# A change to a kernel

A Trainium2 kernel in raw Bass. Each change is traced through the code before it is run; then its result is given, and at the end why.

## The inputs

From the reference program:

~~~python
D_MODEL = 1024
BATCH = 1
SEQ = 512
DEPTH = 2
CHUNK = 64
HEAD_DIM = 64
NORM_EPS = 1e-6
D_RWKV = D_MODEL // 2
N_RWKV_HEADS = D_RWKV // HEAD_DIM
D_CONV = D_MODEL // 2
CONV_WIDTH = 31
LORA_DECAY = 64
LORA_ICLR = 64
LORA_GATE = 128
GN_EPS = 1e-5 * HEAD_DIM
CONV_LN_EPS = 1e-5
COLS_RWKV = 3 * D_RWKV + LORA_DECAY + LORA_ICLR + LORA_GATE
COLS_A = COLS_RWKV + 2 * D_CONV
N_FOX_HEADS = D_MODEL // HEAD_DIM
D_FOX = N_FOX_HEADS * HEAD_DIM
COLS_C = 4 * D_FOX + N_FOX_HEADS
Q_BLOCK = 128
D_FF = 2816
N_A_LAYERS = (DEPTH + 1) // 2
N_C_LAYERS = DEPTH // 2
GRID_W = 64
ROPE_THETA = 10000.0
EPS = 1e-6
MLA_HEADS = 6
MLA_NOPE = 64
MLA_ROPE = 32
MLA_V = 64
MLA_Q_RANK = 256
MLA_KV_RANK = 128
GQA_HEADS = 6
GQA_KV_HEADS = 2
GQA_DIM = 64
GMLP_GROUPS = 4
GMLP_DIM = 64
GMLP_CHUNK = 128
W_A = MLA_HEADS * MLA_V
W_B = GQA_HEADS * GQA_DIM
W_C = GMLP_GROUPS * GMLP_DIM
D_MIX = W_A + W_B + W_C
D_IN = 1568
MEM_TOKENS = 256
MEM_HEADS = 4
MEM_DIM = 128
CONV_W = 3
def setup_inputs(seed=0):
    out = dict(first_inputs(seed))
    for name, value in second_inputs(seed + 1).items():
        if name != "x":
            out[name + "_2"] = value
    return out
def setup_inputs(seed=0):
    import zlib
    import numpy as np
    out = dict(_drawn_inputs(seed))
    spreads = {}
    factors = {'a_lnx_g': 5.072,
     'c_q_norm_g': 7.198,
     'c_k_norm_g': 7.938,
     'mla_q_norm_2': 8.0,
     'gqa_q_norm_2': 8.0,
     'gqa_k_norm_2': 8.0,
     'gmlp_v_norm_2': 5.163,
     'gmlp_b_s_2': 5.412,
     'mem_x_norm_2': 8.0,
     'mem_kv_norm_2': 8.0,
     'ffn_conv_b_2': 8.0}
    for name, (base, spread) in spreads.items():
        noise = np.random.default_rng([zlib.crc32(name.encode()), seed]).standard_normal(out[name].shape)
        drawn = base * np.exp(spread * noise) if base else spread * noise
        out[name] = __import__('jax').numpy.asarray(drawn.astype(out[name].dtype))
    for name, factor in factors.items():
        out[name] = (out[name] * factor).astype(out[name].dtype)
    return out
~~~

## The kernel

This version passes the check below. Parts that the changes do not touch are left out, as marked.

~~~python
from contextlib import ExitStack
import numpy as np
import concourse.bass as bass
from concourse import mybir
ALU = mybir.AluOpType
ACT = mybir.ActivationFunctionType
AX = mybir.AxisListType
F32 = mybir.dt.float32
F32R = mybir.dt.float32r
P128 = 128
T = 512
TT = T // P128
D = 1024
DT = D // P128
FF = 2816
FT = FF // P128
HD = 64
# ... lines 18 to 21 left out
CONVW = 31
# ... lines 23 to 55 left out
def build(nc, dram, out, phases, final=True):
    ctx = ExitStack()
    with ctx:
# ... lines 59 to 66 left out
        H = sb("H", [128, DT, T])
        SC = sb("SC", [128, DT, T])
        HID = sb("HID", [128, FT, T])
# ... lines 70 to 72 left out
        WK = sb("WK", [128, 38, T])
        RS = sb("RS", [128, 2, T])
        VEC = sb("VEC", [128, NVEC])
        VH = sb("VH", [128, 96])
        OMU = sb("OMU", [128, 18])
        CON = sb("CON", [128, NCON])
        ST = sb("ST", [128, 3, 64])
        AS = sb("AS", [128, 4, 8])
        NRM = sb("NRM", [128, 2, TT])
        PST = sb("PST", [128, 2, TT])
        PS = ctx.enter_context(nc.psum_tensor("PS", [128, 8, 512], F32))
# ... lines 84 to 87 left out
        def S(name):
            if name not in sems:
                sems[name] = ctx.enter_context(nc.semaphore(name))
            return sems[name]
        def vec(name, i, n=1):
            o = VEC_OFF[name]
            return VEC[:, o + i:o + i + n] if isinstance(i, int) else VEC[:, bass.ds(i + o, n)]
        def con(name):
            return CON[:, CON_OFF[name]:CON_OFF[name] + dict(CON_SPEC)[name]]
        ident, ones, blk = con("ident"), con("ones"), con("blk")
# ... lines 98 to 102 left out
        for kind, idx in phases:
# ... lines 104 to 166 left out
                pe.wait_ge(S("panel_out"), p.P - 1)
        def bank(slot, i=0):
            return PS[:, 4 * slot + i, :]
        def feature_hi(pe, p, s_, hi, ks, first, i=0, n=T, fresh=None):
# ... lines 171 to 186 stand in the diff
            feature_hi(pe, p, s_, hi, ks, first, i, n, fresh)
            feature_lo(pe, p, s_, lo, ks, last, i, n, fresh)
        def two_tiles(pe, p):
            pe_bank(pe, p)
            for i in range(2):
                feature_piece(pe, p, i, h_hi, h_lo, range(DT), True, True, i)
        def first_tiles(pe, p, n, tiles):
            pe_bank(pe, p)
            pe.wait_ge(S("w_lo"), p.N + tiles)
            for k in range(DT):
                w = slice(128 * k, 128 * k + 128)
# ... lines 198 to 203 left out
            for i in range(tiles):
                feature_lo(pe, p, i, h_lo, range(DT), True, i, fresh=h_fresh(n))
                if i == 0:
                    norm_spread(pe, p, n)
        def first_tokens(pe, p, n, pieces, cols):
            pe_bank(pe, p)
            def part(s_, last_part):
# ... lines 211 to 240 left out
        def token_piece(pe, p, s_, hi, lo, ks, cols, first, last, tiles=TT):
# ... lines 242 to 265 left out
        def norm_square(act, pos, k):
            wait_x(act, pos, k)
            if pos < len(plan):
                gain = input_gain(*plan[pos][:2])
                nc.scalar.activation(WK_R[:, XHI + k, :], X[:, k, :], ACT.Copy, scale=gain(k)).then_inc(S("norm_hi"), 1)
            nc.scalar.activation(SC[:, k, :], X[:, k, :], ACT.Square).then_inc(S("norm_squares"), 1)
# ... lines 272 to 298 left out
        def running(dve, name, at, squares, sq_at, d):
            if 0 < d < DT - 1:
                dve.wait_ge(S(squares), sq_at + d + 1)
                if d > 1:
                    dve.wait_ge(S(name), at + d - 1)
                nc.vector.tensor_tensor(SC[:, 0, :], SC[:, 0, :], SC[:, d, :], ALU.add).then_inc(S(name), 1)
        def early(pos):
            return pos > 0 and plan[pos - 1][0] in ("mixb", "mem", "ffnc")
        def norm_act(act, pos, n, P0):
# ... lines 308 to 314 left out
            nc.scalar.activation(NRM[:, 0, :], PS[:, 4 * (1 - P0 % 2) + 3, 0:T:128], ACT.Sqrt, bias=eps[:, 0:1], scale=1.0 / D).then_inc(S("norm_root"), 1)
# ... lines 316 to 321 left out
        def norm_recip(dve, n):
            dve.wait_ge(S("norm_root"), n + 1)
            nc.vector.reciprocal(NRM[:, 1, :], NRM[:, 0, :]).then_inc(S("norm_recip"), 1)
# ... lines 325 to 337 left out
        def h_hi_t(k, t):
            return WK_R[:, XHI + k, 128 * t:128 * t + 128]
        def h_lo_t(k, t):
# ... lines 341 to 346 stand in the diff
            P0, N0, _, per = where
            return Panel(P0 + d, N0 + d * per, d, P0 + d, N0 + d * per, (N0 + d * per) // 2)
        def out_product(pe, kind, p, hi, lo, fresh, between=None):
            pe_bank(pe, p)
            ks = out_pieces(kind)
            for s_, k in enumerate(ks):
                f = fresh if p.is_first() else None
                feature_hi(pe, p, s_, hi, k, s_ == 0, fresh=f)
                if between and s_ == len(ks) - 1:
                    between()
                feature_lo(pe, p, s_, lo, k, s_ == len(ks) - 1, fresh=f)
        def out_done(eng, p, kind):
            eng.wait_ge(S("piece_done"), p.N + len(out_pieces(kind)))
        def post_pe(pe, kind, where, m, hi, lo, fresh):
            last = out_panel(where, DT - 1)
            sums = 4 * last.slot + 1
            def early_sums():
                pe.wait_ge(S("post_running"), (DT - 2) * (m + 1))
                token_sums(pe, sums, 0, True, False)
            for d in range(DT):
                out_product(pe, kind, out_panel(where, d), hi, lo, fresh, early_sums if d == DT - 1 else None)
            pe.wait_ge(S("post_squares"), DT * (m + 1))
            token_sums(pe, sums, DT - 1, False, True).then_inc(S("post_sum"), 1)
# ... lines 370 to 373 left out
        def want_sqrt(act, n):
            if n > 0:
                act.wait_ge(S("table_wanted"), n)
            nc.scalar.activation(eps[:, 4:5], eps[:, 1:2], ACT.Sqrt).then_inc(S("table_wanted"), 1)
        def post_act(act, kind, where, m, pos, gain):
            n = len(out_pieces(kind))
            for d in range(DT):
# ... lines 381 to 386 left out
                nc.scalar.activation(SC[:, d, :], bank(p.slot), ACT.Square).then_inc(S("post_squares"), 1)
                if d < DT - 1:
                    nc.scalar.activation(F[:, d, :], bank(p.slot), ACT.Copy, scale=gain(d)).then_inc(S("panel_out"), 1)
                ahead(split_hi, act, p, n - 1)
            act.wait_ge(S("post_sum"), m + 1)
            nc.scalar.activation(PST[:, 0, :], PS[:, 4 * p.slot + 1, 0:T:128], ACT.Sqrt, bias=eps[:, 0:1], scale=1.0 / D).then_inc(S("post_root"), 1)
            nc.scalar.activation(F[:, DT - 1, :], bank(p.slot), ACT.Copy, scale=gain(DT - 1)).then_inc(S("panel_out"), 1)
        def post_dve(dve, kind, where, m):
# ... lines 395 to 403 left out
            nc.vector.reciprocal(PST[:, 1, :], PST[:, 0, :]).then_inc(S("post_recip"), 1)
            ahead(split_lo, dve, p, last)
            dve.wait_ge(S("post_spread"), m + 1)
            def add(k):
                dve.wait_ge(S("post_scaled"), DT * m + k + 1)
                nc.vector.tensor_tensor(X[:, k, :], X[:, k, :], F[:, k, :], ALU.add).then_inc(S("x_post"), 1)
# ... lines 410 to 415 left out
        def res_pe(pe, kind, where, hi, lo, fresh):
            for d in range(DT):
                out_product(pe, kind, out_panel(where, d), hi, lo, fresh)
# ... lines 419 to 433 left out
        def res_dve(dve, kind, where, after):
            for d in range(DT):
                p, last = out_panel(where, d), len(out_pieces(kind)) - 1
                for s_ in range(last):
                    ahead(split_lo, dve, p, s_)
                out_done(dve, p, kind)
                nc.vector.tensor_tensor(X[:, d, :], X[:, d, :], bank(p.slot), ALU.add).then_inc(S("panel_out"), 1)
# ... lines 441 to 453 stand in the diff
            load_pieces(sp, group(b, "ffn", 1), lambda e, s_: dram["ffn_dn"][idx, e, :, PIECE * s_:min(PIECE * s_ + PIECE, FT * 128)])
        def ffn_pe(pe, n, b):
            g = group(b, "ffn", 0)
# ... lines 457 to 496 left out
        eps = sb("eps", [128, 5])
        cones = CON[:, CON_OFF["ones"]:CON_OFF["ones"] + 1].to_broadcast([128, T])
        mods = {}
        env = dict(nc=nc, S=S, X=X, H=H, SC=SC, HID=HID, WK=WK, WK_R=WK_R, SC_R=SC_R, H_LO=H_LO, HID_LO=HID_LO, XHI=XHI, RS=RS, VEC=VEC, VH=VH, OMU=OMU,
# ... lines 501 to 505 left out
                   parts_act=parts_act, parts_dve=parts_dve, sb=sb, cones=cones, token_spread=token_spread,
                   out_panel=out_panel, out_product=out_product)
        for kind, maker in makers().items():
# ... lines 509 to 516 left out
        def _(sp):
            sp.dma_start(VEC[:], dram["vec"]).then_inc(S("vec_loaded"), 16)
# ... lines 519 to 538 left out
        def _(pool):
            for i, v in enumerate((EPS, 1.0, GN_EPS, LN_EPS)):
                nc.gpsimd.memset(eps[:, i:i + 1], v).then_inc(S("eps_set"), 1)
# ... lines 542 to 564 left out
        def _(dve):
            dve.wait_ge(S("vec_loaded"), 16)
            nc.vector.tensor_scalar(VH[:], vec("ng", 0, 96), 0.5, None, ALU.mult).then_inc(S("half_gains"), 1)
            nc.vector.tensor_scalar(OMU[:, 0:14], vec("mu", 0, 14), -1.0, 1.0, ALU.mult, ALU.add).then_inc(S("one_minus"), 1)
            nc.vector.tensor_scalar(OMU[:, 14:18], vec("k_a", 0, 4), -1.0, 1.0, ALU.mult, ALU.add).then_inc(S("one_minus"), 1)
# ... lines 570 to 593 left out
        def _(pe):
            pe.wait_ge(S("const_loaded"), 16)
            for pos, (kind, idx, n, b) in enumerate(plan):
# ... lines 597 to 605 left out
                hi0 = mods[kind]["hi0"]
                hi, lo = lambda k: WK_R[:, hi0 + k, :], lambda k: H_LO[:, k, :]
                fresh = "mix_hi", "mix_lo", b["mix"]
# ... lines 609 to 624 left out
        self.slot = P0 % 2
# ... lines 626 to 631 left out
class Steps:
    def __init__(self, eng, sem, at=0):
# ... lines 634 to 637 left out
    def done(self, *instructions):
        for i in instructions:
            self.sig(i)
        self.eng.wait_ge(self.sem, self.n)
def attention(env, spec):
    S, PS, AS, nc, ident = env["S"], env["PS"], env["AS"], env["nc"], env["ident"]
# ... lines 644 to 715 left out
def pair_attention(env, spec):
    S, PS, AS, nc, ident = env["S"], env["PS"], env["AS"], env["nc"], env["ident"]
# ... lines 718 to 829 left out
def turning(env, name, nf, src, rows=None, banks=(7, 3)):
    S, PS, ident = env["S"], env["PS"], env["ident"]
# ... lines 832 to 845 left out
def make_ffnc(env):
    S, PS, HID, SC, H, vec, nc = (env[k] for k in ("S", "PS", "HID", "SC", "H", "vec", "nc"))
    bank, panels = env["bank"], env["panels"]
# ... lines 849 to 861 left out
    def act(act, idx, n, b):
        WK_R = env["WK_R"]
        def one(p, first=False, last=False):
            e = p.e
            for part in range(2):
# ... lines 867 to 874 left out
                nc.scalar.activation(SC[:, 4 * p.slot + part, :], SC[:, 4 * p.slot + 2 + part, :], ACT.Identity,
                                     bias=vec("fcb", idx * 2 * FT + part * FT + e),
                                     scale=vec("fcw", (idx * 3 + 1) * 2 * FT + part * FT + e)).then_inc(S("centre_tap"), 1)
# ... lines 878 to 917 left out
def make_mem(env):
    S, PS, SC, WK, H, vec, nc, flat = (env[k] for k in ("S", "PS", "SC", "WK", "H", "vec", "nc", "flat"))
    bank, ones, eps = env["bank"], env["ones"], env["eps"]
# ... lines 921 to 928 left out
    HI0 = 0
# ... lines 930 to 1040 left out
def make_mixc(env):
    S, PS, SC, HID, WK, H, ST, vec, nc, flat = (env[k] for k in ("S", "PS", "SC", "HID", "WK", "H", "ST", "vec", "nc", "flat"))
    bank, eps, con = env["bank"], env["eps"], env["con"]
# ... lines 1044 to 1050 left out
    HI0 = 8
# ... lines 1052 to 1058 left out
        both = [(2 * g + i, slice(HD * i, HD * i + HD), 32 * i + 2 * g + i) for i in range(2)]
# ... lines 1060 to 1124 left out
    def act(act, idx, n, b):
# ... lines 1126 to 1153 left out
        st = Steps(act, S("fox_act"))
        act.wait_ge(S("panel_out"), P + 13)
        st.done(nc.scalar.activation(tmp, logf, ACT.Abs))
        st.done(nc.scalar.activation(tmp, tmp, ACT.Exp, scale=-1.0))
        st.sig(nc.scalar.activation(tmp, tmp, ACT.Ln, bias=eps[:, 1:2]))
        def placed(fs):
            for f in fs:
                act.wait_ge(S("fox_turned"), f + 1)
                o, scale = (k_hi(f), vec("ckg", 0)) if f < DT else (q_hi[:, f - DT, :], qg)
# ... lines 1163 to 1183 left out
    def dve(dve, idx, n, b):
        st = Steps(dve, S("fox_dve"))
        st.done(nc.vector.tensor_scalar(qg, vec("cqg", 0), HD ** -0.5, None, ALU.mult))
        g = env["group"](b, "mixc", 0)
        tt, stt = nc.vector.tensor_tensor, nc.vector.scalar_tensor_tensor
# ... lines 1189 to 1191 left out
        def sums(i):
# ... lines 1193 to 1215 left out
        def low(fs):
            for f in fs:
                dve.wait_ge(S("fox_hi"), f + 1)
                o, hi, scale = (k_lo[:, f, :], k_hi(f), vec("ckg", 0)) if f < DT else (q_lo[:, f - DT, :], q_hi[:, f - DT, :], qg)
# ... lines 1220 to 1249 left out
def make_mixb(env):
    S, PS, SC, HID, WK, H, RS, vec, nc, flat = (env[k] for k in ("S", "PS", "SC", "HID", "WK", "H", "RS", "vec", "nc", "flat"))
    WK_R, HID_LO, H_LO = env["WK_R"], env["HID_LO"], env["H_LO"]
    eps, con, ones, ident = env["eps"], env["con"], env["ones"], env["ident"]
    tt, ts, stt = nc.vector.tensor_tensor, nc.vector.tensor_scalar, nc.vector.scalar_tensor_tensor
    HI0 = 10
# ... lines 1256 to 1485 left out
    def act(act, idx, n, b):
# ... lines 1487 to 1539 left out
        st = Steps(act, S("hyb_act"), 2 * n)
# ... lines 1541 to 1551 left out
        for f in range(16):
# ... lines 1553 to 1556 left out
            if f == 14:
                act.wait_ge(S("gmlp_sum"), n + 1)
                nc.scalar.activation(MST[:, 1, 0:4], PS[:, A + 2, 0:T:128], ACT.Sqrt, bias=eps[:, 0:1],
                                     scale=1.0 / 256).then_inc(S("gmlp_root"), 1)
            act.wait_ge(S("heads_turned"), 16 * n + f + 1)
            copy(head_hi(f), PS[0:head_rows(f), head_bank(b, f), :], head_scale(f)).then_inc(S("heads_hi"), 1)
        def squared(g):
            act.wait_ge(*((S("at_out"), b["unit"] + TT * (g + 1)) if g < NG - 1 else (S("at_pv"), b["unit"] + TT * NG)))
            nc.scalar.activation(SQO[:, g, :], PS[:, 6 + g % 2, :], ACT.Square).then_inc(S("hyb_o_squares"), 1)
        def beside(u):
            if u == 3:
                act.wait_ge(S("gmlp_normed"), 2 * (n + 1))
                for k in (6, 7):
                    copy(WK_R[:, HI0 + k, :], H[:, k, :]).then_inc(S("mix_hi"), 1)
        att["act"](act, b["unit"], squared, beside)
        act.wait_ge(S("hyb_o_sums"), n + 1)
        nc.scalar.activation(MST[:, 1, 44:52].rearrange("p (i t) -> p i t", i=2), PS[:, 2:4, 0:T:128], ACT.Sqrt, bias=eps[:, 0:1],
                             scale=1.0 / 384).then_inc(S("hyb_o_root"), 1)
        for j in range(6):
            act.wait_ge(S("hyb_o_placed"), 6 * n + j + 1)
            copy(WK_R[:, HI0 + ORDER[2 + j], :], H[:, ORDER[2 + j], :]).then_inc(S("mix_hi"), 1)
    def dve(dve, idx, n, b):
        A, B = halves(b)
        st = Steps(dve, S("hyb_dve"), STEPS * n)
# ... lines 1581 to 1657 left out
        for f in range(16):
            if f == 6:
                for gp in range(2):
                    dve.wait_ge(S("spatial"), 2 * n + gp + 1)
                    stt(out=mixed[gp].rearrange("p (t c) -> p t c", t=TT), in0=PS[:, A + gp, :].rearrange("p (t c) -> p t c", t=TT),
                        scalar=vec("vn", 2 * idx + gp), in1=bs[:, gp, :].unsqueeze(1).to_broadcast([128, TT, 128]),
                        op0=ALU.mult, op1=ALU.add).then_inc(S("mixed_scaled"), 1)
                dve.wait_ge(S("mixed_scaled"), 2 * (n + 1))
                dve.wait_ge(S("hyb_act"), 2 * (n + 1))
                for gp in range(2):
                    tt(U[:, gp, :], U[:, gp, :], mixed[gp], ALU.mult).then_inc(S("gmlp_y"), 1)
# ... lines 1669 to 1673 left out
        nc.vector.reciprocal(MST[:, 0, 0:4], MST[:, 1, 0:4]).then_inc(S("gmlp_recip"), 1)
        def beside(u):
# ... lines 1676 to 1681 left out
            if u == 4:
                for j, k in enumerate((6, 7)):
                    dve.wait_ge(S("mix_hi"), b["mix"] + j + 1)
                    tt(H_LO[:, k, :], H[:, k, :], WK_R[:, HI0 + k, :].bitcast(F32), ALU.subtract).then_inc(S("mix_lo"), 1)
# ... lines 1686 to 1690 left out
        nc.vector.reciprocal(MST[:, 0, 44:52], MST[:, 1, 44:52]).then_inc(S("hyb_o_recip"), 1)
        dve.wait_ge(S("at_out"), b["unit"] + att["n"])
        for j in range(7):
# ... lines 1694 to 1698 left out
            if j >= 1:
                k = ORDER[1 + j]
                dve.wait_ge(S("mix_hi"), b["mix"] + j + 2)
                tt(H_LO[:, k, :], H[:, k, :], WK_R[:, HI0 + k, :].bitcast(F32), ALU.subtract).then_inc(S("mix_lo"), 1)
    return dict(sp=sp, pool=pool, pe=pe, act=act, dve=dve, hi0=HI0, out_pe=out_pe)
def make_mixa(env):
    S, PS, SC, HID, WK, H, RS, ST, vec, nc, flat = (env[k] for k in ("S", "PS", "SC", "HID", "WK", "H", "RS", "ST", "vec", "nc", "flat"))
    eps, con, ones, blk, ident, bank, OMU = (env[k] for k in ("eps", "con", "ones", "blk", "ident", "bank", "OMU"))
# ... lines 1707 to 1710 left out
    PAD = CONVW - 1
    glu = flat(WK, 0, 4 * (T + PAD)).rearrange("p (f t) -> p f t", f=4)
    acc, csq = WK[:, 5:9, :], WK[:, 0:4, :]
    sg, cum, A_, G_ = WK[:, 9:13, :], WK[:, 13:17, :], WK[:, 17:21, :], WK[:, 21:25, :]
    updn, gup, kkn = SC[:, 2, :], SC[:, 3, :], WK[:, 25:29, :]
    e_in, e_inv, bonus = acc, cum, cum
# ... lines 1717 to 1719 left out
    sums, recips = ST[:, 0, 0:32], ST[:, 1, 0:32]
    Vt, At, Bt, Kt = WK[:, 30:34, :], H[:, 0:4, :], WK[:, 34:38, :], H[:, 4:8, :]
# ... lines 1722 to 1724 left out
    NV, Z, W = WK[:, 25:29, :], WK[:, 17:21, :], SC[:, 4:8, :]
    state4 = lambda r, a, n: flat(r, a, 256 * n).rearrange("p (c h v) -> p c h v", c=n, h=NHP)
    E2 = [state4(H, 0, 8), state4(SC, 0, 8)]
    F2 = [state4(WK, 9, 8), state4(HID, 4, 8)]
    S2 = [state4(WK, 25, 8), state4(HID, 18, 6)]
    steps = [flat(RS, 0, 256).rearrange("p (h v) -> p h v", h=NHP), RS[:, 0, 256:512].rearrange("p (h v) -> p h v", h=NHP)]
    y = WK[:, 34:38, :]
# ... lines 1732 to 1737 stand in the diff
        return 16 * (h % 2) + 4 * q + h // 2
    def panel(b, i):
        P0, N0, _, _ = env["group"](b, "mixa", 0)
        return Panel(P0 + i, N0 + i, i, P0 + i, N0 + i, (N0 + i) // 2)
    def sp(sp, idx, n, b):
        load, group = env["load_pieces"], env["group"]
        for i, e in enumerate(ORDER):
# ... lines 1745 to 1747 left out
        load(sp, group(b, "mixa", 1), lambda e, s_: env["dram"]["a_out"][e])
    def pool(pool, idx, n, b):
        pool.wait_ge(S("norm_sum"), b["norm"] + 1)
        pool.dma_start(SC[:, 2:4, :], env["dram"]["a_lora"].rearrange("p (a c) -> p a c", a=2)).then_inc(S("lora_loaded"), 16)
        nc.gpsimd.memset(glu[:, :, 0:PAD], 0.0).then_inc(S("pool_set"), 1)
        pool.wait_ge(S("glu_made"), 4)
# ... lines 1754 to 1759 stand in the diff
            f, o = k % 4, PS[:, LORA[k % 2], :]
            c = slice(128 * f, 128 * f + 128)
            if k >= 2:
                pe.wait_ge(S("lora_copied"), k - 1)
            if k < 8:
                rows = slice(64 * (k // 4), 64 * (k // 4) + 64)
# ... lines 1766 to 1769 left out
        def head_sums(f, o, src, sem):
            for t in range(TT):
                mm = pe.matmul(PS[:, o, 128 * t:128 * t + 128], src[:, f, 128 * t:128 * t + 128], blk, start=(t == 0), stop=(t == TT - 1))
            mm.then_inc(S(sem), 1)
        def head_spread(f, o, sem):
            for t in range(TT):
                for par in range(2):
                    i = 8 * f + 2 * t + par
                    mm = pe.matmul(PS[64 * par:64 * par + 64, o, 128 * t:128 * t + 128], recips[:, i:i + 1].to_broadcast([128, 64]), ident,
                                   start=True, stop=True)
            mm.then_inc(S(sem), 1)
# ... lines 1781 to 1797 left out
        for i in range(22):
# ... lines 1799 to 1804 left out
            if i == 5:
                for f in range(4):
                    pe.wait_ge(S("head_squares"), f + 1)
# ... lines 1808 to 1811 left out
            if i == 8:
                pe.wait_ge(S("head_recips"), 1)
# ... lines 1814 to 1820 left out
            if i == 16:
                pe.wait_ge(S("factors_made"), 12)
                gram(0, (3, 5))
            if i == 19:
                pe.wait_ge(S("lora_copied"), 12)
                for f in range(4):
                    pe.wait_ge(S("factors_made"), 16 + f + 1)
                    pe.matmul(PS[:, BB[f], :], blk, SC[:, 4 + f, :], start=True, stop=True).then_inc(S("kk_sums"), 1)
        pe.wait_ge(S("panel_out"), P + 22)
        pe.wait_ge(S("factors_made"), 28)
        gram(1, (0, 4))
        pe.wait_ge(S("mats_masked"), 2)
        pe.wait_ge(S("factors_made"), 32)
# ... lines 1834 to 1837 left out
        pe.wait_ge(S("factors_made"), 36)
# ... lines 1839 to 1878 left out
        outer(0, BB, [(W, Bt)]).then_inc(S("ef_done"), 1)
        pe.wait_ge(S("wy_copied"), 12)
        outer(0, BA, [(Kt, Vt), (Bt, Z)]).then_inc(S("ef_done"), 1)
        pe.wait_ge(S("ef_copied"), 4)
        outer(1, BB, [(W, Bt)]).then_inc(S("ef_done"), 1)
        pe.wait_ge(S("ef_copied"), 8)
        outer(1, BA, [(Kt, Vt), (Bt, Z)]).then_inc(S("ef_done"), 1)
        rounds = [0]
        def tokens(banks, l, r_, first, last):
            for x in range(4):
                if rounds[0]:
                    pe.wait_ge(S("round_done"), rounds[0])
                for q in range(TT):
                    for par in range(2):
                        for j in range(4):
                            hp = (x + j) % 4
                            h, r, o = 2 * hp + par, slice(C * j, C * j + C), 128 * q + C * j
# ... lines 1896 to 1900 left out
        tokens(BB, W, Qt, True, True)
        pe.wait_ge(S("ef_copied"), 16)
        pe.wait_ge(S("factors_made"), 40)
        tokens(BB, Vt, Gt, True, False)
        tokens(BB, Z, Qt, False, False)
        for c in range(1, NCH):
            ts = slice(C * c, C * c + C)
            if c > 1:
                pe.wait_ge(S("state_ready"), 2 * (c - 1))
            if c < NCH - 1:
                for hp in range(NHP):
                    for par in range(2):
                        rows = slice(64 * par, 64 * par + 64)
                        mm = pe.matmul(PS[rows, BA[2 * (c % 2) + par], 64 * hp:64 * hp + 64], F2[c // 8][rows, c % 8, hp, :], state(c)[rows, hp, :],
                                       start=True, stop=True)
                mm.then_inc(S("fs_done"), 1)
            for par, hp in ((0, 0), (1, 1), (0, 2), (1, 3), (1, 0), (0, 1), (1, 2), (0, 3)):
# ... lines 1918 to 1946 stand in the diff
        def lora(k):
            f = k % 4
            act.wait_ge(S("lora_done"), k + 1)
            src = PS[:, LORA[k % 2], :]
            if k < 8:
                o = sc.activation((sg, A_)[k // 4][:, f, :], src, ACT.Sigmoid, bias=vec(("dbase", "ibase")[k // 4], f))
            else:
                o = sc.activation(G_[:, f, :], src, ACT.Copy)
            o.then_inc(S("lora_copied"), 1)
        shifts = 0
        for i, e in enumerate(ORDER):
# ... lines 1958 to 1961 left out
            if 1 <= i < 5:
                act.wait_ge(S("panel_out"), P + i)
                sc.activation(SC[:, 3 + i, :], K_[:, i - 1, :], ACT.Square, scale=vec("k_k", i - 1)).then_inc(S("head_squares"), 1)
            if i == 5:
                act.wait_ge(S("panel_out"), P + 5)
                sc.activation(lora_in[0:64, :], lora_in[0:64, :], ACT.Tanh).then_inc(S("lora_act"), 1)
            if i == 6:
                act.wait_ge(S("panel_out"), P + 6)
                sc.activation(gate_in, gate_in, ACT.Sigmoid).then_inc(S("lora_act"), 1)
                act.wait_ge(S("kk_floor"), 4)
                sc.activation(sums, sums, ACT.Sqrt).then_inc(S("head_roots"), 1)
            if 7 <= i < 11:
                act.wait_ge(S("panel_out"), P + i)
                sc.activation(cgate[:, i - 7, :], cgate[:, i - 7, :], ACT.Sigmoid).then_inc(S("cgate_made"), 1)
            if i in (11, 12):
                for f in (2 * i - 22, 2 * i - 21):
                    act.wait_ge(S("decay_sums"), 2 * f + 2)
                    sc.activation(e_in[:, f, :], cum[:, f, :], ACT.Exp, scale=-DECAY).then_inc(S("decays"), 1)
                    sc.activation(e_inv[:, f, :], cum[:, f, :], ACT.Exp, scale=DECAY).then_inc(S("decays"), 1)
                    sc.activation(sg[:, f, :], sg[:, f, :], ACT.Exp, scale=-DECAY).then_inc(S("decays"), 1)
            if i == 13:
                act.wait_ge(S("decays"), 12)
                sc.activation(ends, e_in[:, :, C - 1:T:C], ACT.Copy).then_inc(S("decays"), 1)
            if e < 14:
                act.wait_ge(S("proj_scaled"), shifts + 1)
                sc.activation(HID[:, e, :], SC[:, p.slot, :], ACT.Copy, scale=OMU[:, e:e + 1]).then_inc(S("shift_base"), 1)
# ... lines 1988 to 1991 left out
        for f in range(16):
            act.wait_ge(S("rwkv_turned"), f + 1)
            sc.activation((Vt, At, Bt, Kt)[f // 4][:, f % 4, :], PS[:, (3, 5)[f % 2], :], ACT.Copy,
                          scale=-1.0 if f // 4 == 2 else 1.0).then_inc(S("rwkv_placed"), 1)
        for k, (dst, banks) in enumerate(((NV, BA), (W, BB), (Z, BA))):
            act.wait_ge(S("wy_done"), k + 1)
            for q in range(TT):
                sc.activation(dst[:, q, :], PS[:, banks[q], :], ACT.Copy).then_inc(S("wy_copied"), 1)
        for half in range(2):
            for k, (dst, banks) in enumerate(((F2, BB), (E2, BA))):
                act.wait_ge(S("ef_done"), 2 * half + k + 1)
                for j in range(4):
                    o = dst[half].rearrange("p c h v -> p c (h v)")[:, j:8:4, :]
                    sc.activation(o, PS[:, banks[j], :].rearrange("p (c v) -> p c v", c=2), ACT.Copy).then_inc(S("ef_copied"), 1)
        act.wait_ge(S("y_done"), 1)
# ... lines 2007 to 2029 stand in the diff
        tt, stt = ve.tensor_tensor, ve.scalar_tensor_tensor
        st = Steps(dve, S("rwkv_dve"))
        def decay(f):
            dve.wait_ge(S("lora_copied"), f + 1)
            ve.tensor_tensor_scan(cum[:, f, :], con("reset"), sg[:, f, :], 0.0, ALU.mult, ALU.add).then_inc(S("decay_sums"), 1)
            dve.wait_ge(S("decay_sums"), 2 * f + 1)
            tt(sg[:, f, :], cum[:, f, :], sg[:, f, :], ALU.subtract).then_inc(S("decay_sums"), 1)
        def kk_floor():
            for f in range(4):
                dve.wait_ge(S("kk_sums"), f + 1)
                ve.tensor_scalar(sums[:, 8 * f:8 * f + 8], PS[:, KKB[f], 0:T:64], 1e-24, None, ALU.max).then_inc(S("kk_floor"), 1)
        def kk_recip():
            dve.wait_ge(S("head_roots"), 1)
            ve.reciprocal(recips, sums).then_inc(S("head_recips"), 1)
        def kk_made():
            dve.wait_ge(S("panel_out"), P + 4)
            for f in range(4):
                dve.wait_ge(S("kk_sums"), 4 + f + 1)
                stt(out=kkn[:, f, :], in0=K_[:, f, :], scalar=vec("k_k", f), in1=PS[:, KKB[f], :], op0=ALU.mult, op1=ALU.mult).then_inc(S("factors_made"), 1)
        def glu_made(f):
# ... lines 2050 to 2053 left out
            tt(glu[:, f, PAD:PAD + T], cval[:, f, :], cgate[:, f, :], ALU.mult).then_inc(S("glu_made"), 1)
        def k_made(fs):
# ... lines 2056 to 2059 left out
            dve.wait_ge(S("factors_made"), 4)
# ... lines 2061 to 2068 left out
        def beta_made():
            for f in range(4):
                tt(beta[:, f, :], kkn[:, f, :], A_[:, f, :], ALU.mult).then_inc(S("factors_made"), 1)
            dve.wait_ge(S("factors_made"), 12)
        def alpha_made():
            for f in range(4):
                tt(alpha[:, f, :], kkn[:, f, :], sg[:, f, :], ALU.mult).then_inc(S("factors_made"), 1)
        def chunks(x, f):
            return x[:, f, :].rearrange("p (c t) -> p c t", t=C)
        def at_ends(dst, src):
            dve.wait_ge(S("decays"), 13)
            for f in range(4):
                tt(chunks(dst, f), chunks(src, f), ends[:, f, :].unsqueeze(2).to_broadcast([128, NCH, C]), ALU.mult).then_inc(S("factors_made"), 1)
        def rk_made():
            dve.wait_ge(S("panel_out"), P + 18)
            for f in range(4):
                stt(out=SC[:, 4 + f, :], in0=R_[:, f, :], scalar=vec("r_k", f), in1=K_[:, f, :], op0=ALU.mult, op1=ALU.mult).then_inc(S("factors_made"), 1)
        def rho_made():
            for f in range(4):
                tt(rho[:, f, :], R_[:, f, :], e_in[:, f, :], ALU.mult).then_inc(S("factors_made"), 1)
        def kappa_made():
            for f in range(4):
                tt(kappa[:, f, :], K_[:, f, :], e_inv[:, f, :], ALU.mult).then_inc(S("factors_made"), 1)
        def kappa_end_made():
            dve.wait_ge(S("kk_sums"), 12)
            dve.wait_ge(S("factors_made"), 28)
            at_ends(kappa_end, kappa)
        def masked(kind, banks, dst, m):
            for par in range(2):
# ... lines 2098 to 2104 stand in the diff
                j, f = taps[done[0]]
                src, w = glu[:, f, j:j + T], vec("cw", 4 * j + f)
                if j == 0:
# ... lines 2108 to 2114 stand in the diff
        extras = {6: [kk_floor], 7: [kk_recip], 8: [], 9: [kk_made, lambda: decay(0)], 10: [lambda: decay(1), lambda: decay(2)],
                  11: [lambda: decay(3), lambda: glu_made(0)], 12: [lambda: k_made((0, 1)), lambda: glu_made(1)],
                  13: [lambda: k_made((2, 3)), lambda: glu_made(2)], 14: [a_scaled, lambda: glu_made(3)], 15: [alpha_made, beta_made],
                  16: [lambda: at_ends(beta_end, beta)], 17: [lambda: masked(0, (3, 5), M_, "mlow")],
                  18: [rk_made], 19: [rho_made], 20: [kappa_made], 21: [kappa_end_made]}
        shifts = 0
        for i, e in enumerate(ORDER):
# ... lines 2122 to 2126 left out
            if e < 14:
                tt(SC[:, p.slot, :], bank(p.slot), RS[:, 1, :], ALU.mult).then_inc(S("proj_scaled"), 1)
            else:
                tt(HID[:, e, :], bank(p.slot), RS[:, 1, :], ALU.mult).then_inc(S("panel_out"), 1)
            for job in extras.get(i, ()):
                job()
            if e < 14:
                dve.wait_ge(S("shift_base"), shifts + 1)
                stt(out=HID[:, e, 1:T], in0=SC[:, p.slot, 0:T - 1], scalar=vec("mu", e), in1=HID[:, e, 1:T],
                    op0=ALU.mult, op1=ALU.add).then_inc(S("panel_out"), 1)
                shifts += 1
        dve.wait_ge(S("panel_out"), P + 22)
        for f in range(4):
            dve.wait_ge(S("kk_sums"), 8 + f + 1)
            tt(bonus[:, f, :], V_[:, f, :], PS[:, BB[f], :], ALU.mult).then_inc(S("factors_made"), 1)
        masked(1, (0, 4), Nt, "mup")
        dve.wait_ge(S("mats_masked"), 2)
        st.done(ve.transpose(Mp, M_.rearrange("p h s -> p s h")))
        dve.wait_ge(S("pool_set"), 3)
        for s in range(C - 1):
            m, a = C - 1 - s, s + 1
            o = prod[:, 0:m * a].rearrange("p (t a) -> p t a", t=m)
            st.done(tt(o, Mp[:, s, a:C].unsqueeze(2).to_broadcast([128, m, a]), Tp[:, s, 0:a].unsqueeze(1).to_broadcast([128, m, a]), ALU.mult))
            st.done(tt(Tp[:, a:C, 0:a], Tp[:, a:C, 0:a], o, ALU.add))
# ... lines 2151 to 2161 stand in the diff
                dve.wait_ge(S("state_ready"), 2 * (c - 1))
            d = steps[c % 2]
            st.done(tt(d, state(c), ends[:, :, c:c + 1].to_broadcast([128, NHP, 64]), ALU.mult))
            st.done(tt(d, d, E2[c // 8][:, c % 8], ALU.add))
            conv(1)
            dve.wait_ge(S("fs_done"), c)
            for par in range(2):
# ... lines 2169 to 2196 stand in the diff
def _cols(a):
    a = np.asarray(a)
    a = a.reshape(-1, 128)
    return a.T
# ... lines 2201 to 2206 left out
def _constants():
# ... lines 2208 to 2210 left out
    rows = np.repeat(np.arange(T // 64, dtype=np.float32), 64)
    colm = np.tile(np.arange(64, dtype=np.float32), T // 64)
# ... lines 2213 to 2298 left out
~~~

## The check

Each version is built for the chip and then run in the instruction-level simulator with its race detector on. The run must end, and the outputs must be finite and agree with the reference within bounds. A version can fail by a data race, a semaphore race, a deadlock, NaN or inf, wrong values, a read of memory that it has not written, or a refusal by the build. The simulator fills memory that was never written with NaN and refuses most reads of bytes that still belong to an earlier tile. The race detector takes semaphore waits and drains, with what follows from them, as order. Queue order serves between TensorE's matmuls and transposes, except in the row-tile case below; on another engine it does not order a compute instruction's write after an earlier compute instruction's read, whatever the distance. It also counts as data races, when nothing orders them, two engines on one PSUM bank and 32-partition quadrant, reads included; two matmuls from different row tiles of one tiling mode into one bank and quadrant; and two Pool instructions in which different Q7 cores both read or both write the same 16 partitions, the cores being counted from each operand's start partition. A wait on an engine's compute instruction covers its earlier compute instructions. Most reads of SBUF or PSUM bytes last written under another tensor's name are refused, padding included.

## Change 1, to the kernel above

~~~diff
--- before.py
+++ after.py
@@ -171,16 +171,16 @@
             slot = p.nslot(s_)
             pe.wait_ge(S("w_lo"), p.N + (s_ + 1))
             for b_, k in enumerate(ks):
-                w, o = slice(128 * b_, 128 * b_ + 128), PS[:, 4 * p.slot + i, 0:n]
+                w, o = slice(128 * (k % 8), 128 * (k % 8) + 128), PS[:, 4 * p.slot + i, 0:n]
                 if fresh:
-                    pe.wait_ge(S(fresh[0]), fresh[2] + k + 1)
+                    pe.wait_ge(S(fresh[0]), fresh[2] + min(ks) + b_ + 1)
                 pe.matmul(o, WHI[:, slot, w], hi(k), start=(first and b_ == 0), stop=False)
                 pe.matmul(o, WLO[:, slot, w], hi(k), start=False, stop=False)
         def feature_lo(pe, p, s_, lo, ks, last, i=0, n=T, fresh=None):
             for b_, k in enumerate(ks):
-                w, o = slice(128 * b_, 128 * b_ + 128), PS[:, 4 * p.slot + i, 0:n]
+                w, o = slice(128 * (k % 8), 128 * (k % 8) + 128), PS[:, 4 * p.slot + i, 0:n]
                 if fresh:
-                    pe.wait_ge(S(fresh[1]), fresh[2] + k + 1)
+                    pe.wait_ge(S(fresh[1]), fresh[2] + min(ks) + b_ + 1)
                 mm = pe.matmul(o, WHI[:, p.nslot(s_), w], lo(k), start=False, stop=(last and b_ == len(ks) - 1))
             mm.then_inc(S("piece_done"), 1)
         def feature_piece(pe, p, s_, hi, lo, ks, first, last, i=0, n=T, fresh=None):
@@ -341,6 +341,8 @@
             return H_LO[:, k, 128 * t:128 * t + 128]
         F = WK
         def out_pieces(kind):
+            if kind == "mixa":
+                return [[4, 5, 6, 7, 0, 1, 2, 3]]
             nk = {"ffn": FT, "ffnc": FT, "mem": 4}.get(kind, DT)
             return [list(range(k, min(k + 8, nk))) for k in range(0, nk, 8)]
         def out_panel(where, d):
@@ -441,13 +443,13 @@
                 if after:
                     running(dve, "norm_running", (DT - 2) * early_before[after[0]], "norm_squares", DT * after[1], d - 1)
                 ahead(split_lo, dve, p, last)
-        def parts_act(act, made, at, n, hi0):
-            for k in range(n):
+        def parts_act(act, made, at, n, hi0, order=None):
+            for k in order or range(n):
                 made(act, k)
                 nc.scalar.activation(WK_R[:, hi0 + k, :], H[:, k, :], ACT.Copy).then_inc(S("mix_hi"), 1)
-        def parts_dve(dve, at, n, hi0):
-            for k in range(n):
-                dve.wait_ge(S("mix_hi"), at + k + 1)
+        def parts_dve(dve, at, n, hi0, order=None):
+            for j, k in enumerate(order or range(n)):
+                dve.wait_ge(S("mix_hi"), at + j + 1)
                 nc.vector.tensor_tensor(H_LO[:, k, :], H[:, k, :], WK_R[:, hi0 + k, :].bitcast(F32), ALU.subtract).then_inc(S("mix_lo"), 1)
         def ffn_sp(sp, idx, b):
             load_pieces(sp, group(b, "ffn", 0), lambda e, s_: dram["ffn_gu"][idx, e, :, PIECE * s_:PIECE * s_ + PIECE])
@@ -1732,6 +1734,9 @@
     HI0 = 25
     BA, BB = [0, 4, 3, 5], [6, 7, 1, 2]
     KKB, LORA = [1, 2, 3, 5], [6, 7]
+    OUT_ORDER = (4, 5, 6, 7, 0, 1, 2, 3)
+    OWN = 3
+    SPREAD = [BA[1], BA[2], BA[3], BB[3]]
     def state(c):
         return E2[0][:, 0] if c == 1 else S2[0][:, c - 2] if c < 10 else S2[1][:, c - 10]
     def hc(h, q):
@@ -1754,6 +1759,16 @@
         nc.gpsimd.memset(Tp, 0.0).then_inc(S("pool_set"), 1)
         pool.wait_ge(S("pool_set"), 2)
         nc.gpsimd.memset(flat(HID, 16, 1024)[:, 0:1024:C + 1], 1.0).then_inc(S("pool_set"), 1)
+        pool.wait_ge(S("factors_made"), 24)
+        part, o = WK[:, 29, :], acc[:, OWN, :]
+        for j in range(CONVW):
+            w = vec("cw", 4 * j + OWN).to_broadcast([128, T])
+            if j > 0:
+                pool.wait_ge(S("conv_pool"), 2 * j)
+            nc.gpsimd.tensor_tensor(part, glu[:, OWN, j:j + T], w, ALU.mult).then_inc(S("conv_pool"), 1)
+            pool.wait_ge(S("conv_pool"), 2 * j + 1)
+            before = vec("cb", OWN).to_broadcast([128, T]) if j == 0 else o
+            nc.gpsimd.tensor_tensor(o, part, before, ALU.add).then_inc(S("conv_pool"), 1)
     def pe(pe, idx, n, b):
         P = b["P"]
         def lora(k):
@@ -1918,29 +1933,30 @@
                 rows = slice(64 * par, 64 * par + 64)
                 mm = pe.matmul(PS[rows, BB[hp], ts], state(c)[rows, hp, :], rho[rows, hp, ts], start=False, stop=(c == NCH - 1))
         mm.then_inc(S("y_done"), 1)
+        pe.wait_ge(S("conv_tap"), 3 * CONVW)
+        pe.wait_ge(S("conv_pool"), 2 * CONVW)
+        for f in range(4):
+            mm = pe.matmul(PS[:, BA[0], :], ones, acc[:, f, :], start=(f == 0), stop=(f == 3))
+        mm.then_inc(S("ln_sums"), 1)
         for f in range(4):
             pe.wait_ge(S("y_copied"), f + 1)
-            pe.matmul(PS[:, BA[f], :], blk, y[:, f, :], start=True, stop=True).then_inc(S("gn_sums"), 1)
+            pe.matmul(PS[:, BB[f], :], blk, y[:, f, :], start=True, stop=True).then_inc(S("gn_sums"), 1)
+        for f in range(4):
+            pe.wait_ge(S("ln_squares"), f + 1)
+            for t in range(TT):
+                mm = pe.matmul(PS[:, BA[1], 128 * t:128 * t + 128], csq[:, f, 128 * t:128 * t + 128], ones, start=(f == 0 and t == 0),
+                               stop=(f == 3 and t == TT - 1))
+        mm.then_inc(S("ln_sums"), 1)
         for f in range(4):
             pe.wait_ge(S("head_squares"), 4 + f + 1)
             head_sums(f, BB[f], SC[:, 4:8, :], "gn_sums")
+        pe.wait_ge(S("ln_recip"), 1)
+        for t in range(TT):
+            mm = pe.matmul(PS[:, BA[0], 128 * t:128 * t + 128], recips[:, t:t + 1].to_broadcast([128, 128]), ident, start=True, stop=True)
+        mm.then_inc(S("ln_sums"), 1)
         pe.wait_ge(S("head_recips"), 2)
         for f in range(4):
-            head_spread(f, BA[f], "gn_sums")
-        pe.wait_ge(S("conv_tap"), 4 * CONVW)
-        for f in range(4):
-            mm = pe.matmul(PS[:, BB[0], :], ones, acc[:, f, :], start=(f == 0), stop=(f == 3))
-        mm.then_inc(S("gn_sums"), 1)
-        for f in range(4):
-            pe.wait_ge(S("head_squares"), 8 + f + 1)
-            for t in range(TT):
-                mm = pe.matmul(PS[:, BB[1], 128 * t:128 * t + 128], csq[:, f, 128 * t:128 * t + 128], ones, start=(f == 0 and t == 0),
-                               stop=(f == 3 and t == TT - 1))
-        mm.then_inc(S("gn_sums"), 1)
-        pe.wait_ge(S("head_recips"), 3)
-        for t in range(TT):
-            mm = pe.matmul(PS[:, BB[2], 128 * t:128 * t + 128], recips[:, t:t + 1].to_broadcast([128, 128]), ident, start=True, stop=True)
-        mm.then_inc(S("gn_sums"), 1)
+            head_spread(f, SPREAD[f], "gn_sums")
     def act(act, idx, n, b):
         P = b["P"]
         sc = nc.scalar
@@ -2007,23 +2023,23 @@
         for f in range(4):
             sc.activation(y[:, f, :], PS[:, BB[f], :], ACT.Copy).then_inc(S("y_copied"), 1)
         for f in range(4):
+            act.wait_ge(S("ln_centred"), f + 1)
+            sc.activation(csq[:, f, :], acc[:, f, :], ACT.Square).then_inc(S("ln_squares"), 1)
+        for f in range(4):
             act.wait_ge(S("centred"), f + 1)
             sc.activation(SC[:, 4 + f, :], y[:, f, :], ACT.Square).then_inc(S("head_squares"), 1)
+        act.wait_ge(S("ln_sums"), 2)
+        sc.activation(sums[:, 0:TT], PS[:, BA[1], 0:T:128], ACT.Sqrt, bias=eps[:, 3:4], scale=1.0 / 512).then_inc(S("ln_root"), 1)
+        act.wait_ge(S("ln_recip"), 1)
         for f in range(4):
             act.wait_ge(S("gn_sums"), 4 + f + 1)
             sc.activation(sums[:, 8 * f:8 * f + 8], PS[:, BB[f], 0:T:64], ACT.Sqrt, bias=eps[:, 2:3], scale=1.0 / HD).then_inc(S("head_roots"), 1)
-        for f in range(4):
-            act.wait_ge(S("centred"), 4 + f + 1)
-            sc.activation(csq[:, f, :], acc[:, f, :], ACT.Square).then_inc(S("head_squares"), 1)
-        act.wait_ge(S("gn_sums"), 14)
-        act.wait_ge(S("gn_sums"), 12)
-        sc.activation(sums[:, 0:TT], PS[:, BB[1], 0:T:128], ACT.Sqrt, bias=eps[:, 3:4], scale=1.0 / 512).then_inc(S("head_roots"), 1)
         for f in range(4):
             act.wait_ge(S("ln_normed"), f + 1)
             sc.activation(H[:, 4 + f, :], acc[:, f, :], ACT.Silu, scale=vec("cln_g", f), bias=vec("cln_b", f)).then_inc(S("conv_out"), 1)
         def made(act, k):
             act.wait_ge(*((S("rwkv_out"), k + 1) if k < 4 else (S("conv_out"), k - 3)))
-        env["parts_act"](act, made, b["mix"], DT, HI0)
+        env["parts_act"](act, made, b["mix"], DT, HI0, OUT_ORDER)
     def dve(dve, idx, n, b):
         P = b["P"]
         ve = nc.vector
@@ -2098,7 +2114,7 @@
                 dve.wait_ge(S("mats_done"), 2 * kind + par + 1)
                 tt(dst[:, 16 * par:16 * par + 16, :], PS[:, banks[par], :].rearrange("p (h s) -> p h s", h=16),
                    con(m).unsqueeze(1).to_broadcast([128, 16, C]), ALU.mult).then_inc(S("mats_masked"), 1)
-        taps = [(j, f) for j in range(CONVW) for f in range(4)]
+        taps = [(j, f) for j in range(CONVW) for f in range(OWN)]
         done = [0]
         def conv(count):
             for _ in range(min(count, len(taps) - done[0])):
@@ -2108,7 +2124,7 @@
                     dve.wait_ge(S("glu_made"), 4)
                     i = ve.tensor_scalar(acc[:, f, :], src, w, vec("cb", f), ALU.mult, ALU.add)
                 else:
-                    dve.wait_ge(S("conv_tap"), done[0] - 3)
+                    dve.wait_ge(S("conv_tap"), done[0] - 2)
                     i = stt(out=acc[:, f, :], in0=src, scalar=w, in1=acc[:, f, :], op0=ALU.mult, op1=ALU.add)
                 i.then_inc(S("conv_tap"), 1)
                 done[0] += 1
@@ -2151,11 +2167,11 @@
         ve.transpose(Tt.rearrange("p h t -> p t h"), Tp).then_inc(S("inverse"), 1)
         masked(2, (6, 7), Gt, "mupi")
         masked(3, (1, 2), Qt, "mupin")
-        conv(68)
+        conv(62)
         for f in range(4):
             dve.wait_ge(S("round_done"), 4)
             tt(rho[:, f, :], rho[:, f, :], PS[:, BB[f], :], ALU.add).then_inc(S("factors_made"), 1)
-        conv(20)
+        conv(22)
         dve.wait_ge(S("ef_copied"), 16)
         for c in range(1, NCH - 1):
             if c > 1:
@@ -2169,28 +2185,28 @@
                 rows = slice(64 * par, 64 * par + 64)
                 f_s = PS[rows, BA[2 * (c % 2) + par], 0:256].rearrange("p (h v) -> p h v", h=NHP)
                 tt(state(c + 1)[rows], d[rows], f_s, ALU.add).then_inc(S("state_ready"), 1)
+        assert done[0] == len(taps)
+        dve.wait_ge(S("ln_sums"), 1)
+        dve.wait_ge(S("conv_tap"), len(taps))
+        dve.wait_ge(S("conv_pool"), 2 * CONVW)
+        for f in range(4):
+            stt(out=acc[:, f, :], in0=PS[:, BA[0], :], scalar=-1.0 / 512, in1=acc[:, f, :], op0=ALU.mult, op1=ALU.add).then_inc(S("ln_centred"), 1)
         for f in range(4):
             dve.wait_ge(S("gn_sums"), f + 1)
-            stt(out=y[:, f, :], in0=PS[:, BA[f], :], scalar=-1.0 / HD, in1=y[:, f, :], op0=ALU.mult, op1=ALU.add).then_inc(S("centred"), 1)
-        conv(6)
+            stt(out=y[:, f, :], in0=PS[:, BB[f], :], scalar=-1.0 / HD, in1=y[:, f, :], op0=ALU.mult, op1=ALU.add).then_inc(S("centred"), 1)
+        dve.wait_ge(S("ln_root"), 1)
+        ve.reciprocal(recips[:, 0:TT], sums[:, 0:TT]).then_inc(S("ln_recip"), 1)
+        dve.wait_ge(S("ln_sums"), 3)
+        for f in range(4):
+            tt(acc[:, f, :], acc[:, f, :], PS[:, BA[0], :], ALU.mult).then_inc(S("ln_normed"), 1)
         dve.wait_ge(S("head_roots"), 5)
         ve.reciprocal(recips, sums).then_inc(S("head_recips"), 1)
-        conv(len(taps))
-        dve.wait_ge(S("conv_tap"), 4 * CONVW)
-        dve.wait_ge(S("gn_sums"), 13)
-        for f in range(4):
-            stt(out=acc[:, f, :], in0=PS[:, BB[0], :], scalar=-1.0 / 512, in1=acc[:, f, :], op0=ALU.mult, op1=ALU.add).then_inc(S("centred"), 1)
         for f in range(4):
             dve.wait_ge(S("gn_sums"), 8 + f + 1)
-            st.done(stt(out=y[:, f, :], in0=y[:, f, :], scalar=vec("lnx_g", f), in1=PS[:, BA[f], :], op0=ALU.mult, op1=ALU.mult))
+            st.done(stt(out=y[:, f, :], in0=y[:, f, :], scalar=vec("lnx_g", f), in1=PS[:, SPREAD[f], :], op0=ALU.mult, op1=ALU.mult))
             st.done(stt(out=y[:, f, :], in0=y[:, f, :], scalar=vec("lnx_b", f), in1=bonus[:, f, :], op0=ALU.add, op1=ALU.add))
             tt(H[:, f, :], y[:, f, :], G_[:, f, :], ALU.mult).then_inc(S("rwkv_out"), 1)
-        dve.wait_ge(S("head_roots"), 6)
-        ve.reciprocal(recips[:, 0:TT], sums[:, 0:TT]).then_inc(S("head_recips"), 1)
-        dve.wait_ge(S("gn_sums"), 15)
-        for f in range(4):
-            tt(acc[:, f, :], acc[:, f, :], PS[:, BB[2], :], ALU.mult).then_inc(S("ln_normed"), 1)
-        env["parts_dve"](dve, b["mix"], DT, HI0)
+        env["parts_dve"](dve, b["mix"], DT, HI0, OUT_ORDER)
     return dict(sp=sp, pool=pool, pe=pe, act=act, dve=dve, hi0=HI0)
 def makers():
     return dict(ffnc=make_ffnc, mem=make_mem, mixc=make_mixc, mixb=make_mixb, mixa=make_mixa)
~~~

### Trace

1. Hunks in order.
 - `feature_hi`/`feature_lo`: the weight slice is `128 * (k % 8)`, and fresh waits become `min(ks) + b_ + 1`.
 - `out_pieces`: mixa gets `[[4,5,6,7,0,1,2,3]]`.
 - `parts_act`/`parts_dve`: optional order.
 - mixa constants `OUT_ORDER`, `OWN`, `SPREAD`.
 - Pool: conv for feature 3, using WK[29], acc[3] and `conv_pool`.
 - PE tail: new `ln_sums`; gn sums move to the BB banks, spreads to `SPREAD`.
 - ACT tail: `ln_squares`, `ln_root`; conv parts come first.
 - DVE: 93 taps with a shorter chain; `ln_centred`, `ln_recip`; the end is reordered.

2. Weight slices. For natural pieces 0..7, 8..15 and 16..21, `k % 8` equals `b_`, and `min(ks) + b_ + 1` equals k+1, so they are unchanged. For mixa, k=4 reads weight columns 512:640 and waits count 1; k=7 waits 4; k=0 waits 5; k=3 waits 8. The producers count in the same order: `for k in order or range(n)` on ACT, and `at + j + 1` on DVE. mixb has its own `out_pe`, whose body is left out; nothing printed shows it passing a permuted list.

3. Is Pool's start late enough? acc[3] is WK[8], which is also `e_in[:, 3]`. Increments of `factors_made`: kk 4, alpha 8, beta 12, beta_end 16, rk 20, rho 24, kappa 28, kappa_end 32. The PE's `16 + f + 1` for rk and the later 36 and 40 agree. So 24 means `rho_made` is finished, the last printed reader of `e_in`. ACT's copy to `ends` finished before beta_end through `decays` 13. `glu_made` 4 was waited earlier, and Pool's pad memset is covered by `pool_set` 2. VEC's load precedes DVE's work, hence 24.

4. Pool loop. j=0: multiply → 1, wait 1, add `cb` → 2. j=1: wait 2, multiply → 3, wait 3, add → 4. j=30: wait 60, multiply → 61, wait 61, add → 62 = `2 * CONVW`. Every RAW and WAR on `part` and `o` has a wait. All operands are SBUF, 128 partitions, from partition 0, so each Q7 core stays on its own rows. `[128,1]` broadcast to T reads with step 0, and PSUM is not touched.

5. Does another name hold WK[29]? Printed regions are kkn/NV/S2[0] at 25:29, Vt at 30:34 and Kt's neighbours Bt and y at 34:38, so 29 lies between. mix_hi for k=4 writes 25+4=29, on ACT after the silus, which follow `ln_normed`, which follows DVE's `conv_pool` 62 wait. XHI is left out. It needs eight consecutive slots read by PE through the panels, while WK 9:29 is being written in that time; the printed uses leave 29..36 or 30..37. Starting at 29 cannot be excluded from print, nor can a left-out name on that slot.

6. DVE taps. With three features, tap number d follows d-3 on the same row, finished at count d-2: `done[0] - 2` is right (d=3 waits 1, d=92 waits 90). Total: 62 + 22 + one in each of c=1..14 reaches 93, capped by the `min`; the assert holds. Semaphore target `3 * CONVW` = 93 agrees.

7. First LN sums in bank 0. The last `fs` use is c=14, banks BA[0], BA[1] = 0 and 4; c=13 used 3 and 5. PE waited `state_ready` 28 at c=15, so DVE's reads are over. acc is complete by 93 and 62. DVE overwrites acc only after `ln_sums` 1. csq is WK 0:4, under glu: ACT writes it after `ln_centred`, which is after both conv completions. That alias is safe.

8. GN sums in BB. y accumulated there; `y_copied` f+1 frees BB[f] before the overwrite. DVE centres from BB[f]; the second sums wait `head_squares` 4+f+1, which ACT issues after `centred` f+1. The early squares give 4 and these give 8. ACT's roots wait `gn_sums` 5..8. Counts agree.

9. Scratch `sums`/`recips`. ACT writes sums[0:4] → `ln_root`; DVE reads → `ln_recip`; ACT waits `ln_recip` before rewriting sums. PE reads recips[0:4] for `ln_sums` 3; DVE waits that before `reciprocal(recips, sums)`. Roots total 1+4=5, recips 2. Bank 0's respread waits `ln_recip`, later on DVE than all `ln_centred` reads. `ln_normed` reading acc follows `ln_sums` 3, behind `ln_squares` 4, so both the RAW and ACT's read are ordered.

10. `SPREAD` = banks 4, 3, 5, 2. Bank 4 held the csq sums, read by ACT before `ln_root`, before `ln_recip`, which PE waited. Banks 3 and 5 are idle. Bank 2's last reader is ACT's root for f=3, covered by `head_recips` 2 after `head_roots` 5.

11. Can the output product overwrite a bank still being read? PE may start panel 0 at `mix_hi` 1, which is now k=4 and no longer implies any `rwkv_out`. DVE may then still read banks 4, 3, 5 and 2. Panel 0 has the parity of mixa's first panel, since 22 panels precede it. If mixa opens the plan with P=0, slot 0 gives bank 0, and `SPREAD` leaves that bank out. Its last reader is `ln_normed`, and ACT runs all four silus, waiting `ln_normed` 4, before the first copy. An odd start would put it in bank 4 and race with DVE's f=0 read. The plan's numbers are left out; an A layer as first phase gives the even one. Panel 1, bank 4, is issued after panel 0's lo passes, which wait `mix_lo` 8, after all of DVE's reads.

12. Cyclic waits? DVE centres LN after `ln_sums` 1 alone, then GN after ACT's y copies; ACT squares both; PE sums csq then y squares; ACT roots LN; DVE reciprocal; PE and ACT proceed; DVE norms, waits `head_roots` 5, PE spreads. ACT's silus wait only `ln_normed`, then come copies 4..7, and copies 0..3 follow `rwkv_out`. DVE issues those before its parts. Each wait points backward.

13. H overlaps. Silu writes H 4:8 (old Kt), after `y_done`. mix_hi's early writes hit WK 29..32 (part, Vt), whose PE reads precede `y_done`; y at 34:38, G_ at 21:25 and bonus at 13:17 are untouched. The subtraction waits `mix_hi`, so ACT has read H first. Final y: `gn_sums` 9 follows the squares, and `st.done` orders the steps.

14. No fault is found. Riskiest is panel 0 over DVE's late spread reads, closed by `SPREAD` omitting `BA[0]` if the first slot is 0; next is WK[29] against left-out names. A pass is forecast.

Verdict before the run: it passes the check (chance of passing: 80 in 100).

### Result

The version passed the check. It also gave the right result on a Trainium2 chip.

## Why change 1 passed

A near version failed with a data race:

~~~text
PsumBankConflict: PSUM bank conflict (core 0): PE WRITE(PS) and the earlier DVE READ(PS) both use PSUM bank 0, partitions 0-31, and nothing orders them: the earlier instruction is DVE instruction #554 and engine PE is only synchronized with DVE instructions through #551.
[cut]
~~~

From that version to this one:

~~~diff
--- before.py
+++ after.py
@@ -1945,5 +1945,5 @@
             pe.wait_ge(S("ln_squares"), f + 1)
             for t in range(TT):
-                mm = pe.matmul(PS[:, BA[0], 128 * t:128 * t + 128], csq[:, f, 128 * t:128 * t + 128], ones, start=(f == 0 and t == 0),
+                mm = pe.matmul(PS[:, BA[1], 128 * t:128 * t + 128], csq[:, f, 128 * t:128 * t + 128], ones, start=(f == 0 and t == 0),
                                stop=(f == 3 and t == TT - 1))
         mm.then_inc(S("ln_sums"), 1)
@@ -2030,5 +2030,5 @@
             sc.activation(SC[:, 4 + f, :], y[:, f, :], ACT.Square).then_inc(S("head_squares"), 1)
         act.wait_ge(S("ln_sums"), 2)
-        sc.activation(sums[:, 0:TT], PS[:, BA[0], 0:T:128], ACT.Sqrt, bias=eps[:, 3:4], scale=1.0 / 512).then_inc(S("ln_root"), 1)
+        sc.activation(sums[:, 0:TT], PS[:, BA[1], 0:T:128], ACT.Sqrt, bias=eps[:, 3:4], scale=1.0 / 512).then_inc(S("ln_root"), 1)
         act.wait_ge(S("ln_recip"), 1)
         for f in range(4):
~~~

The place that breaks most easily is the second LN sum. PE enters it after `pe.wait_ge(S("ln_squares"), f + 1)`. At f=0 that proves one ACT square, and through it one `ln_centred`: only the first of four DVE instructions that read `PS[:, BA[0], :]`. The other three may still be reading bank 0.

The version shown writes the sums to `PS[:, BA[1], ...]`, bank 4, and ACT reads them there. Bank 4's last state-loop reads, at c=14, are over: PE waited `state_ready` 28 at c=15. PE returns to bank 0 only after `ln_recip`, which DVE issues after all four centring reads.

The near version wrote and read these sums in `BA[0]`. Its message has a PE write meeting DVE's read of bank 0, instruction #554, with PE synchronized only through #551. Likely #551 is the f=0 centring and #554 the f=3 one, three instructions later; the message names no lines.

The deciding rule is in the message and in the Trainium skill's PSUM page: two engines on one bank and 32-partition quadrant must be ordered, reads included. That page says such an overlap raises an error on trn2. The near version was not run on a chip here.

The trace in hindsight. Steps 7, 9 and 10 decided it: banks 0 and 4 are free after `state_ready` 28, bank 0 is rewritten only after `ln_recip`, and bank 4 holds the csq sums. No step says why those sums may not use bank 0, and step 14 ranked another access riskiest.

Step 12, "after `ln_sums` 1 alone", is false: DVE also waits `conv_tap` 93 and `conv_pool` 62. Step 14, "only rounding order in row 3 changes", is false: row 3 keeps its order, and `out_pieces` makes the mixa output product accumulate k=4..7 before 0..3.

Steps 2, 5 and 11 rested on left-out lines (mixb's `out_pe`, `XHI` and other names on WK[29], the plan's first slot); the pass settles those doubts for this build.

To carry over. When a matmul group is moved ahead or retargeted to a PSUM bank that every trip of a loop on another engine reads, check that the wait before its first write covers the loop's last read, not just the trip with the same index.
